# A change to a kernel

A Trainium2 kernel in Tile. Each change is traced through the code before it is run; then its result is given, and at the end why.

## The inputs

From the reference program:

~~~python
D_MODEL = 2048
BATCH = 1
SEQ = 256
DEPTH = 1
MEM_LEN = 256
N_BRANCH = 4
MIX_WIDTH = D_MODEL // 4
NSA_HEAD_DIM = 64
NSA_HEADS = MIX_WIDTH // NSA_HEAD_DIM
NSA_KV_GROUPS = 2
NSA_GQA = NSA_HEADS // NSA_KV_GROUPS
NSA_N_BRANCH = 3
NSA_CMP_LEN = 32
NSA_CMP_STRIDE = 16
NSA_SEL_BLOCK = 64
NSA_N_SEL = 16
NSA_WINDOW = 512
NSA_Q_BLOCK = 128
NSA_FORCE_SCORE = 1e6
HGRN_HEAD_DIM = 128
HGRN_HEADS = MIX_WIDTH // HGRN_HEAD_DIM
HGRN_CHUNK = 64
HGRN_F_MIN = 1e-6
POOL_WINDOWS = (2, 4, 8, 16)
POOL_GROUPS = 4
POOL_GROUP_DIM = MIX_WIDTH // POOL_GROUPS
SG_CHUNK = 128
SG_HEADS = 4
SG_HEAD_DIM = MIX_WIDTH // SG_HEADS
X_HEADS = 4
X_HEAD_DIM = 128
X_WIDTH = X_HEADS * X_HEAD_DIM
D_FF = 5632
CONV_WIDTH = 3
LN_EPS = 1e-5
NEG_INF = -1e30
DEEPNORM_ALPHA = (2 * DEPTH) ** 0.25
DEEPNORM_BETA = (8 * DEPTH) ** -0.25
W_IN_COLS = sum(IN_SPLITS)
kernel_name = 'hybrid_nsa_hgrn2_pool_sgu_deepnorm'
~~~

The reference program's inputs, by name, type and shape:

~~~text
x: float32 [1, 256, 2048]
mem: float32 [1, 256, 2048]
w_in: float32 [1, 2048, 13080]
nsa_cmp_pos: float32 [1, 2, 32, 64]
nsa_cmp_w: float32 [1, 2, 32, 64, 64]
hgrn_lb_logits: float32 [1, 512]
hgrn_norm_g: float32 [1, 512]
pool_w: float32 [1, 4, 128, 128]
pool_scale: float32 [1, 512]
sg_ln_g: float32 [1, 512]
sg_ln_b: float32 [1, 512]
sg_w: float32 [1, 4, 128, 128]
sg_b: float32 [1, 4, 128]
w_branch: float32 [1, 4, 512, 2048]
w_mix_out: float32 [1, 2048, 2048]
ln_mix_g: float32 [1, 2048]
ln_mix_b: float32 [1, 2048]
mem_ln_g: float32 [2048]
mem_ln_b: float32 [2048]
xattn_q: float32 [1, 2048, 512]
xattn_k: float32 [1, 2048, 512]
xattn_v: float32 [1, 2048, 512]
xattn_o: float32 [1, 512, 2048]
ln_x_g: float32 [1, 2048]
ln_x_b: float32 [1, 2048]
ffn_in: float32 [1, 2048, 11264]
ffn_conv_w: float32 [1, 3, 5632]
ffn_conv_b: float32 [1, 5632]
ffn_out: float32 [1, 5632, 2048]
ln_ffn_g: float32 [1, 2048]
ln_ffn_b: float32 [1, 2048]
~~~

## The kernel

This version passes the check below.

~~~python
from contextlib import ExitStack
import numpy as np
import concourse.bass as bass
import concourse.tile as tile
from concourse import mybir
from concourse._compat import with_exitstack
F32 = mybir.dt.float32
F32R = mybir.dt.float32r
AF = mybir.ActivationFunctionType
ALU = mybir.AluOpType
AX = mybir.AxisListType
P = 128
T = 256
D = 2048
FF = 5632
EPS = 1e-5
ALPHA = 2.0 ** 0.25
NEG = -1e32
C_ID = 0
C_D0 = 128
C_D1 = 256
C_DC = 512
C_RM = 544
C_EPS = 545
C_MEMG = 546
C_MEMB = 562
C_MIXG = 578
C_MIXB = 594
C_LXG = 610
C_LXB = 626
C_PSC = 642
C_CW = 646
C_CB = 778
C_POS = 822
C_SEL = 886
C_END = 1014
def PLAN(v0):
    t = [3, 5, 7, 9] + [11, 12] + [13, 13, 14, 15, 15, 15] + [16, 16, 17, 17, 17, 17]
    return {v0 + i: v0 + a for i, a in enumerate(t)}
def PLAN2(v0):
    t = [15, 15, 15, 15, 15, 15, 17, 17, 18, 19, 20, 21]
    return {v0 + 6 + i: v0 + a for i, a in enumerate(t)}
FS = 6
WAIT2 = (5, 5)
LEVELS = (64, 32, 16, 8, 4, 2, 1)
CH_F, CH_Q, CH_I, CH_G = "hf", "hq", "hi", "hg"
@with_exitstack
def trunk_kernel(ctx: ExitStack, tc: tile.TileContext, A, out: bass.AP):
    nc = tc.nc
    ctx.enter_context(tc.manual_schedule())
    p_raw = ctx.enter_context(tc.tile_pool(name="raw", bufs=3))
    p_wh = ctx.enter_context(tc.tile_pool(name="wh", bufs=4))
    p_wl = ctx.enter_context(tc.tile_pool(name="wl", bufs=4))
    p_g = ctx.enter_context(tc.tile_pool(name="g", bufs=32))
    p_h = ctx.enter_context(tc.tile_pool(name="h", bufs=8))
    p_c = ctx.enter_context(tc.tile_pool(name="c", bufs=1))
    p_s = ctx.enter_context(tc.tile_pool(name="s", bufs=8))
    p_mm = ctx.enter_context(tc.tile_pool(name="mm", bufs=4, space=bass.MemoryType.PSUM))
    p_sd = ctx.enter_context(tc.tile_pool(name="sd", bufs=4, space=bass.MemoryType.PSUM))
    uid = [0]
    def nm(s):
        uid[0] += 1
        return f"{s}_{uid[0]}"
    def g_tile(shape, dt=F32, s="g"):
        return p_g.tile(shape, dt, tag="g", name=nm(s))
    def h_tile(shape, dt=F32, s="h"):
        return p_h.tile(shape, dt, tag="h", name=nm(s))
    def s_tile(n, s="s"):
        return p_s.tile([P, n], F32, tag=f"s{n}", name=nm(s))
    def mm_ps(s="mm"):
        return p_mm.tile([P, 512], F32, tag="mm", name=nm(s))
    def sd_ps(s="sd"):
        return p_sd.tile([P, 512], F32, tag="sd", name=nm(s))
    def rf(ap):
        return ap.bitcast(F32)
    V, S, G, PE = nc.vector, nc.scalar, nc.gpsimd, nc.tensor
    def split(h_out, l_out, src):
        S.copy(h_out, src)
        V.tensor_sub(l_out, src, rf(h_out))
    units = A["units"]
    st = {"dma": 0, "prep": 0}
    raws = {}
    preps = {}
    xraw = []
    XT = []
    def issue_x(k0, n):
        r = xraw[k0 // 4]
        nc.sync.dma_start(r[:, k0 % 4:k0 % 4 + n, :], A["xT"][:, k0:k0 + n, :])
    def issue_dma():
        u = st["dma"]
        if u >= len(units):
            return
        src, n = units[u]
        if u < 4:
            xraw.append(g_tile([P, 4, T], s="xtraw"))
        r = p_raw.tile([P, 4, n], F32, tag="raw", name=nm("raw"))
        rr = r.rearrange("p a n -> p (a n)")
        if u == 0:
            issue_x(0, 1)
            for q in range(4):
                nc.sync.dma_start(rr[:, q * n:(q + 1) * n], src[:, q * n:(q + 1) * n])
                if q < 3:
                    issue_x(q + 1, 1)
        else:
            if u < 4:
                issue_x(4 * u, 4)
            nc.sync.dma_start(rr, src)
        raws[u] = r
        st["dma"] += 1
    deep = 290
    spill = {i for i in range(8, deep) if i % 3 == 2}
    plan, plan2 = {}, {}
    def prep_one():
        i = st["prep"]
        u, hh = divmod(i, 2)
        if u >= len(units):
            return
        while st["dma"] <= u:
            issue_dma()
        n = units[u][1]
        r = raws[u]
        if i in spill:
            wh, wl = g_tile([P, 2, n], F32R, s="wh"), g_tile([P, 2, n], F32R, s="wl")
        else:
            wh = p_wh.tile([P, 2, n], F32R, tag="wh", name=nm("wh"))
            wl = p_wl.tile([P, 2, n], F32R, tag="wl", name=nm("wl"))
        if i < 8:
            x2 = g_tile([P, 2, 2, T], F32R, s="xT")
            XT.append(x2)
            step_ = 1 if i < 2 else 2
            for q in range(0, 2, step_):
                split(x2[:, q:q + step_, 0, :], x2[:, q:q + step_, 1, :], xraw[u][:, 2 * hh + q:2 * hh + q + step_, :])
                split(wh[:, q:q + step_, :], wl[:, q:q + step_, :], r[:, 2 * hh + q:2 * hh + q + step_, :])
        else:
            split(wh, wl, r[:, 2 * hh:2 * hh + 2, :])
        preps[i] = (wh, wl)
        st["prep"] += 1
        if hh == 1:
            del raws[u]
            issue_dma()
    cur = [0]
    def next_half(ahead=None):
        i = cur[0]
        cur[0] += 1
        if ahead is None:
            ahead = 4 if 8 <= i < deep - 4 else 2
        prep_to(plan.get(i, i + ahead))
        return preps.pop(i)
    def prep_to(i):
        while st["prep"] <= min(i, 2 * len(units) - 1):
            prep_one()
    active = []
    def step():
        for gen in list(active):
            try:
                next(gen)
            except StopIteration:
                active.remove(gen)
    def drain():
        while active:
            step()
    def tm_half(ps, X, hb, nk, w, t):
        wh, wl = w
        n = wh.shape[2]
        for j in range(2):
            first = hb == 0 and j == 0
            last = hb == nk // 2 - 1 and j == 1
            xh = X[hb][:, j, 0, t * P:(t + 1) * P]
            xl = X[hb][:, j, 1, t * P:(t + 1) * P]
            PE.matmul(ps[:, :n], xh, wh[:, j, :], start=first, stop=False)
            PE.matmul(ps[:, :n], xh, wl[:, j, :], start=False, stop=False)
            PE.matmul(ps[:, :n], xl, wh[:, j, :], start=False, stop=last)
    def skewed(parts, evac, keep=None):
        base = cur[0]
        ws = []
        for t in range(2):
            ps = keep[t] if keep else None
            for k, (X, hb, nk, ev) in enumerate(parts):
                if t == 0:
                    ws.append(next_half())
                if ps is None:
                    ps = mm_ps()
                tm_half(ps, X, hb, nk, ws[k], t)
                if ev is not None:
                    evac(ps, ev, t)
                    ps = None
                if t == 1:
                    prep_to(plan2.get(base + k, base + len(parts) + k))
                step()
    def chunk_tm(X, nk, evac):
        ps = [mm_ps(), mm_ps()]
        for hb in range(nk // 2):
            w = next_half()
            for t in range(2):
                tm_half(ps[t], X, hb, nk, w, t)
            if hb == nk // 2 - 1:
                evac(ps)
            step()
    def chunk_fm(X, nk, evac, alloc=None):
        ps = [(alloc or mm_ps)() for _ in range(4)]
        for hb in range(nk // 2):
            wh, wl = next_half()
            for c in range(4):
                for j in range(2):
                    first = hb == 0 and j == 0
                    last = hb == nk // 2 - 1 and j == 1
                    x2 = X[hb][:, j, :, :].rearrange("p a t -> p (a t)")
                    if first:
                        PE.matmul(ps[c], wh[:, j, c * P:(c + 1) * P], x2, start=True, stop=False)
                    PE.matmul(ps[c][:, :T], wl[:, j, c * P:(c + 1) * P], X[hb][:, j, 0, :], start=False, stop=False)
                    if not first:
                        PE.matmul(ps[c], wh[:, j, c * P:(c + 1) * P], x2, start=False, stop=last)
            if hb == nk // 2 - 1:
                evac(ps)
            step()
    def fm_sum(dst, ps, scale=1.0, shape=None):
        tmp = h_tile([P, T], s="fmt")
        S.activation(tmp, ps[:, T:], AF.Copy, scale=scale)
        src, t2 = ps[:, :T], tmp[:, :]
        if shape is not None:
            src, t2 = shape(src), shape(t2)
        V.scalar_tensor_tensor(dst, src, scale, t2, op0=ALU.mult, op1=ALU.add)
    cst = p_c.tile([P, C_END], F32, tag="cst", name="cst")
    ident = cst[:, C_ID:C_ID + P]
    eps = cst[:, C_EPS:C_EPS + 1]
    def consts():
        while st["dma"] < 4:
            yield
        nc.sync.dma_start(cst, A["cst"])
    def load(name, shape, s, pool=g_tile):
        t_ = pool(shape, s=s)
        G.dma_start(t_, A[name])
        return t_
    def load_row(name, n, s, pool=h_tile):
        t_ = pool([P, n], s=s)
        G.dma_start(t_, A[name].partition_broadcast(P))
        return t_
    BR = {}
    def br_alloc(n):
        BR[n] = [g_tile([P, 2, 2, T], F32R, s=f"br{n}") for _ in range(2)]
    done = set()
    hg = {}
    def hg_f(ps):
        fs = g_tile([P, 2, 512], s="hgf")
        for t in range(2):
            S.activation(fs[:, t, :], ps[t], AF.Sigmoid)
        hg["f"] = fs
    def hg_q(ps):
        hg["qk"] = [g_tile([P, 4, 2, P], s="qk") for _ in range(2)]
        for h in range(4):
            tmp = h_tile([P, T], s="fmt")
            S.copy(tmp, ps[h][:, T:])
            for t in range(2):
                V.tensor_add(hg["qk"][t][:, h, 1, :], ps[h][:, t * P:(t + 1) * P], tmp[:, t * P:(t + 1) * P])
        hg["q_ok"] = True
    def hg_i(ps):
        iv = g_tile([P, 2, 512], s="hgi")
        for t in range(2):
            S.copy(iv[:, t, :], ps[t])
        hg["i"] = iv
    def hg_g(ps):
        sg = g_tile([P, 2, 512], s="hgs")
        ng = load_row("norm_g", 512, "ng")
        for t in range(2):
            S.activation(sg[:, t, :], ps[t], AF.Silu)
            V.tensor_mul(sg[:, t, :], sg[:, t, :], ng)
        hg["sg"] = sg
    def hgrn():
        while st["dma"] < 5:
            yield
        lg = h_tile([P, 512], s="lg")
        nc.sync.dma_start(lg, A["lb_logits"].partition_broadcast(P))
        lbt = h_tile([P, 512], s="lb")
        oml = h_tile([P, 512], s="oml")
        hgm_raw = g_tile([P, 1024], s="hgmr")
        nc.sync.dma_start(hgm_raw, A["hgM"][:, 0:1024])
        hgm_raw2 = h_tile([P, 512], s="hgmr2")
        nc.sync.dma_start(hgm_raw2, A["hgM"][:, 640:1152])
        yield
        V.tensor_sub(lbt, lg, lg)
        S.activation(lbt, lbt, AF.Exp)
        yield
        V.reciprocal(oml, lbt)
        yield
        V.tensor_mul(lbt, lbt, oml)
        V.tensor_sub(lbt, lbt, lbt)
        V.tensor_scalar(oml, lbt, -1.0, 1.0, op0=ALU.mult, op1=ALU.add)
        hgm = g_tile([P, 1024], F32R, s="hgm")
        G.tensor_copy(hgm, hgm_raw)
        hgm2 = h_tile([P, 512], F32R, s="hgm2")
        G.tensor_copy(hgm2, hgm_raw2)
        hmask = load("hgmask", [P, 8, P], "hmask")
        yield
        while "f" not in hg:
            yield
        fs = hg["f"]
        lf = g_tile([P, 2, 512], s="lf")
        for t in range(2):
            f = fs[:, t, :]
            V.tensor_mul(f, f, oml)
            V.tensor_add(f, f, lbt)
            V.tensor_scalar(f, f, 1e-6, None, op0=ALU.max)
            S.activation(lf[:, t, :], f, AF.Ln)
            V.tensor_scalar(f, f, -1.0, 1.0, op0=ALU.mult, op1=ALU.add)
            yield
        lh = g_tile([P, 2, 512], F32R, s="lh")
        ll = g_tile([P, 2, 512], F32R, s="ll")
        for t in range(2):
            split(lh[:, t, :], ll[:, t, :], lf[:, t, :])
            yield
        while "q_ok" not in hg:
            yield
        qk = hg["qk"]
        for t in range(2):
            pt = sd_ps()
            for h in range(4):
                PE.transpose(pt[:, h * P:(h + 1) * P], fs[:, t, h * P:(h + 1) * P], ident)
            S.copy(qk[t][:, :, 0, :], pt.rearrange("p (h t) -> p h t", h=4))
            yield
        at = {}
        xs = {}
        def stage_a(h, t):
            x = g_tile([P, 8, P], s="X")
            for q in range(2):
                pe = sd_ps()
                for k, w in enumerate((lh, ll)):
                    c0 = t * P + q * 512
                    lhsT = w[:, t, h * P:(h + 1) * P]
                    rhs = hgm[:, c0:c0 + 512] if c0 + 512 <= 1024 else hgm2
                    PE.matmul(pe, lhsT, rhs, start=k == 0, stop=k == 1)
                S.activation(x[:, 4 * q:4 * q + 4, :], pe.rearrange("p (l t) -> p l t", l=4), AF.Exp)
            b = qk[t][:, h, :, :]
            ci, l0 = (0, 1) if t == 0 else (7, 0)
            V.tensor_mul(x[:, ci, :], x[:, ci, :], b[:, t, :])
            for n, m in enumerate(LEVELS):
                v = bass.AP(tensor=b.tensor, offset=b.offset, ap=[list(b.ap[0]), [2 * m, P // (2 * m)], [P + m, 2], [1, m]])
                xv = x[:, l0 + n, :].rearrange("p (b two m) -> p b two m", two=2, m=m)
                V.tensor_tensor(xv, xv, v, op=ALU.mult)
            xs[h, t] = (x, ci, l0)
        def stage_b(h, t):
            x, ci, l0 = xs[h, t]
            pm = g_tile([P, 8, P], s="Pm")
            for q in range(2):
                pp = sd_ps()
                for r in range(4):
                    n = 4 * q + r
                    o = pp[:, r * P:(r + 1) * P]
                    if n < 7:
                        PE.matmul(o, x[:, l0 + n, :], x[:, l0 + n, :], start=True, stop=True)
                    else:
                        PE.matmul(o, qk[t][:, h, 0, :], qk[t][:, h, 1, :], start=True, stop=True)
                V.tensor_mul(pm[:, 4 * q:4 * q + 4, :], pp.rearrange("p (l t) -> p l t", l=4), hmask[:, 4 * q:4 * q + 4, :])
            a = h_tile([P, 3, P], s="At") if t == 0 else at[h]
            at[h] = a
            V.tensor_reduce(out=a[:, t, :], in_=pm.rearrange("p l t -> p t l"), axis=AX.X, op=ALU.add)
            if t == 1:
                x0, c0, _ = xs[h, 0]
                pc = sd_ps()
                PE.matmul(pc[:, :P], x0[:, c0, :], x[:, ci, :], start=True, stop=True)
                S.copy(a[:, 2, :], pc[:, :P])
                del xs[h, 0], xs[h, 1]
        ot = [None, None]
        while "i" not in hg or "sg" not in hg:
            yield
        iv, sg = hg["i"], hg["sg"]
        on = g_tile([P, 2, 512], s="hgo")
        hss = s_tile(8, "hss")
        def stage_c(h):
            a = at[h]
            po = sd_ps()
            hs = slice(h * P, (h + 1) * P)
            PE.matmul(po[:, :P], a[:, 0, :], iv[:, 0, hs], start=True, stop=True)
            PE.matmul(po[:, P:2 * P], a[:, 2, :], iv[:, 0, hs], start=True, stop=False)
            PE.matmul(po[:, P:2 * P], a[:, 1, :], iv[:, 1, hs], start=False, stop=True)
            S.copy(on[:, :, hs], po[:, :2 * P].rearrange("p (t c) -> p t c", t=2))
            sq = h_tile([P, 2, P], s="sq")
            for t in range(2):
                S.activation(sq[:, t, :], on[:, t, hs], AF.Square, accum_out=hss[:, 2 * h + t:2 * h + t + 1])
        its = [(h, t) for h in range(4) for t in range(2)]
        for n, (h, t) in enumerate(its):
            stage_a(h, t)
            yield
            stage_b(h, t)
            if n >= 3 and t == 1:
                stage_c(h - 1)
        yield
        yield
        stage_c(3)
        yield
        br_alloc(1)
        hr = s_tile(8, "hr")
        V.tensor_scalar(hr, hss, 1.0 / P, EPS, op0=ALU.mult, op1=ALU.add)
        S.activation(hr, hr, AF.Sqrt)
        V.reciprocal(hr, hr)
        for t in range(2):
            for h in range(4):
                hs = slice(h * P, (h + 1) * P)
                V.scalar_tensor_tensor(on[:, t, hs], on[:, t, hs], hr[:, 2 * h + t:2 * h + t + 1], sg[:, t, hs], op0=ALU.mult, op1=ALU.mult)
        yield
        for t in range(2):
            pt = sd_ps()
            for h in range(4):
                PE.transpose(pt[:, h * P:(h + 1) * P], on[:, t, h * P:(h + 1) * P], ident)
            for q in range(2):
                o = BR[1][q]
                split(o[:, :, 0, t * P:(t + 1) * P], o[:, :, 1, t * P:(t + 1) * P],
                      pt[:, q * 256:(q + 1) * 256].rearrange("p (j t) -> p j t", j=2))
            yield
        done.add(1)
    ns = {}
    def ns_kv(ps):
        kc = h_tile([P, T], s="kc")
        vc = h_tile([P, T], s="vc")
        fm_sum(kc, ps[0])
        fm_sum(vc, ps[1])
        kb = ns["kb"]
        for b in range(2):
            tmp = h_tile([P, T], s="fmt")
            S.copy(tmp, ps[2 + b][:, T:])
            for g in range(2):
                r = slice(64 * g, 64 * g + 64)
                V.tensor_add(kb[r, b, g, :], ps[2 + b][r, :T], tmp[r, :])
        ns["kc"], ns["vc"] = kc, vc
    def ns_q(ps):
        qt = g_tile([P, 4, T], s="nq")
        for j in range(4):
            fm_sum(qt[:, j, :], ps[j], scale=0.125)
        ns["q"] = qt
    def ns_v(ps):
        vp = ns["vp"]
        gs = s_tile(48, "gs")
        for t in range(2):
            pv = ps[t][:, :T].rearrange("p (b g e) -> p b g e", b=2, g=2)
            for g in range(2):
                S.copy(vp[:, t, :, g, 64 * g:64 * g + 64], pv[:, :, g, :])
            S.activation(gs[:, 24 * t:24 * t + 24], ps[t][:, T:T + 24], AF.Sigmoid)
        gv = gs[:, 0:24].rearrange("p (j n g) -> p j n g", j=4, n=3)[:, :, 0, :]
        V.tensor_scalar(gv, gv, cst[:, C_RM:C_RM + 1], None, op0=ALU.mult)
        ns["gs"] = gs
    def nsa_pre():
        ns["kb"] = g_tile([P, 2, 2, T], s="kb")
        G.memset(ns["kb"], 0.0)
        yield
        ns["vp"] = g_tile([P, 2, 2, 2, P], s="vp")
        G.memset(ns["vp"], 0.0)
        ns["kcb"] = p_c.tile([P, 2, 16], F32, tag="kcb", name="kcb")
        G.memset(ns["kcb"], 0.0)
        yield
    def nsa():
        while "kc" not in ns:
            yield
        wts = []
        for i in range(2):
            w = g_tile([P, 8, P], s="wc")
            G.dma_start(w, A["wcmp"][i])
            wts.append(w)
        tbs = []
        for kv, nme in enumerate(("kc", "vc")):
            src = ns[nme]
            tb = h_tile([P, 32, 16], s="tb")
            V.memset(tb[:, :, 15:16], 0.0)
            ov = bass.AP(tensor=src.tensor, offset=src.offset, ap=[list(src.ap[0]), [1, 32], [16, 15]])
            pos = cst[:, C_POS + 32 * kv:C_POS + 32 * kv + 32]
            V.tensor_tensor(tb[:, :, 0:15], ov, pos.unsqueeze(2).to_broadcast([P, 32, 15]), op=ALU.add)
            tbs.append(tb)
        yield
        vcm = load("vcmask", [P, 4, P], "vcm", pool=h_tile)
        css = []
        for kv in range(2):
            pc = sd_ps()
            for i in range(4):
                u = 4 * kv + i
                w = wts[u]
                for l in range(8):
                    tv = tbs[kv][:, 8 * i + l, :]
                    first, last = i == 0 and l == 0, i == 3 and l == 7
                    PE.matmul(pc[:16, :P], tv, w[:, l, :], start=first, stop=last)
                if u + 2 < 8:
                    w = g_tile([P, 8, P], s="wc")
                    G.dma_start(w, A["wcmp"][u + 2])
                    wts.append(w)
                yield
            cs = h_tile([16, P], s="cs")
            S.copy(cs, pc[:16, :P])
            css.append(cs)
        kcs, vcs = css
        yield
        pr_ = sd_ps()
        PE.matmul(pr_[:, :P], cst[:16, C_SEL:C_SEL + P], vcs, start=True, stop=True)
        vcb = h_tile([P, 4, P], s="vcb")
        V.tensor_tensor(vcb, pr_[:, :P].unsqueeze(1).to_broadcast([P, 4, P]), vcm, op=ALU.mult)
        pk = sd_ps()
        PE.transpose(pk[:, :16], kcs, ident[:16, :16])
        kcb = ns["kcb"]
        for g in range(2):
            r = slice(64 * g, 64 * g + 64)
            S.copy(kcb[r, g, 0:15], pk[r, 0:15])
        while "q" not in ns or "gs" not in ns:
            yield
        qt, kb, vp, gs = ns["q"], ns["kb"], ns["vp"], ns["gs"]
        br_alloc(0)
        kbv = kb.rearrange("p b g s -> p (b g) s")
        yield
        pcts = []
        for t in range(2):
            pc = sd_ps()
            for j in range(4):
                PE.matmul(pc[:, 32 * j:32 * j + 32], qt[:, j, t * P:(t + 1) * P], kcb.rearrange("p g c -> p (g c)"), start=True, stop=True)
            sc = h_tile([P, 8, 16], s="sc")
            dc = cst[:, C_DC + 16 * t:C_DC + 16 * t + 16]
            for j in range(4):
                for g in range(2):
                    n = 2 * j + g
                    V.scalar_tensor_tensor(sc[:, n, :], dc, 2.0 ** -(4 * g + j + 1), pc[:, 16 * n:16 * n + 16], op0=ALU.mult, op1=ALU.add)
            mx = s_tile(8, "mx")
            V.tensor_reduce(out=mx, in_=sc, axis=AX.X, op=ALU.max)
            V.tensor_sub(sc, sc, mx.unsqueeze(2).to_broadcast([P, 8, 16]))
            S.activation(sc, sc, AF.Exp)
            sm = s_tile(8, "sm")
            V.tensor_reduce(out=sm, in_=sc[:, :, 0:15], axis=AX.X, op=ALU.add)
            V.reciprocal(sm, sm)
            gv = gs[:, 24 * t:24 * t + 24].rearrange("p (j n g) -> p j n g", j=4, n=3)[:, :, 0, :]
            V.tensor_mul(sm.rearrange("p (j g) -> p j g", j=4), sm.rearrange("p (j g) -> p j g", j=4), gv)
            V.tensor_mul(sc, sc, sm.unsqueeze(2).to_broadcast([P, 8, 16]))
            yield
            pt = sd_ps()
            PE.transpose(pt[:, :P], sc.rearrange("p n c -> p (n c)"), ident)
            pct = h_tile([P, P], s="pct")
            S.copy(pct, pt[:, :P])
            pcts.append(pct)
        pr = {}
        def stage_s(j, t):
            n = P * (t + 1)
            dd = cst[:, C_D0:C_D0 + P] if t == 0 else cst[:, C_D1:C_D1 + T]
            sp = g_tile([P, 4, n], s="S")
            mx = s_tile(4, "mx")
            sm = s_tile(4, "sm4")
            lhsT = qt[:, j, t * P:(t + 1) * P]
            for b in range(2 - (t == 0)):
                ps = sd_ps()
                if t == 0:
                    PE.matmul(ps, lhsT, kbv[:, :, 0:P], start=True, stop=True)
                    for g in range(2):
                        V.scalar_tensor_tensor(sp[:, g::2, :], dd.unsqueeze(1).to_broadcast([P, 2, P]), 2.0 ** -(4 * g + j + 1),
                                               ps.rearrange("p (b g s) -> p b g s", b=2, g=2)[:, :, g, :], op0=ALU.mult, op1=ALU.add)
                else:
                    PE.matmul(ps, lhsT, kb[:, b, :, :].rearrange("p g s -> p (g s)"), start=True, stop=True)
                    for g in range(2):
                        V.scalar_tensor_tensor(sp[:, 2 * b + g, :], dd, 2.0 ** -(4 * g + j + 1), ps[:, g * T:(g + 1) * T], op0=ALU.mult, op1=ALU.add)
            V.tensor_reduce(out=mx, in_=sp, axis=AX.X, op=ALU.max, negate=True)
            for n_ in range(4):
                S.activation(sp[:, n_, :], sp[:, n_, :], AF.Exp, bias=mx[:, n_:n_ + 1], accum_out=sm[:, n_:n_ + 1])
            V.reciprocal(sm, sm)
            c0 = 24 * t + 6 * j + 2
            V.tensor_mul(sm, sm, gs[:, c0:c0 + 4])
            for n_ in range(4):
                V.tensor_scalar(sp[:, n_, :], sp[:, n_, :], sm[:, n_:n_ + 1], None, op0=ALU.mult)
            pr[j, t] = sp
        pts = {}
        def stage_t(j, t):
            sp = pr.pop((j, t))
            pt_s = g_tile([P, t + 1, 4, P], s="PT")
            for k in range(t + 1):
                pt = sd_ps()
                for n_ in range(4):
                    PE.transpose(pt[:, n_ * P:(n_ + 1) * P], sp[:, n_, k * P:(k + 1) * P], ident)
                if k == 0:
                    S.copy(pt_s[:, k, :, :], pt.rearrange("p (n t) -> p n t", n=4))
                else:
                    V.tensor_copy(pt_s[:, k, :, :], pt.rearrange("p (n t) -> p n t", n=4))
            pts[j, t] = pt_s
        def stage_o(j, t):
            pt_s = pts.pop((j, t))
            po = sd_ps()
            k_ = 0
            tot = 4 * (t + 1) + 1
            for k in range(t + 1):
                for n_ in range(4):
                    b, g = divmod(n_, 2)
                    PE.matmul(po[:, :P], vp[:, k, b, g, :], pt_s[:, k, n_, :], start=k_ == 0, stop=False)
                    k_ += 1
            PE.matmul(po[:, :P], vcb[:, j, :], pcts[t], start=False, stop=True)
            o = BR[0][j // 2]
            split(o[:, j % 2, 0, t * P:(t + 1) * P], o[:, j % 2, 1, t * P:(t + 1) * P], po[:, :P])
        its = [(j, t) for t in range(2) for j in range(4)]
        for n in range(len(its) + 3):
            if n >= 3:
                stage_o(*its[n - 3])
            if 2 <= n < len(its) + 2:
                stage_t(*its[n - 2])
            yield
            if n < len(its):
                stage_s(*its[n])
            yield
        done.add(0)
    pl = {}
    def pl_c(ps):
        c = g_tile([P, 2, 512], s="plc")
        for t in range(2):
            S.copy(c[:, t, :], ps[t])
        pl["c"] = c
    def pool_mix():
        bands = []
        for i in range(2):
            b = g_tile([P, 2, 384], s="band")
            G.dma_start(b, A["band"][:, 2 * i:2 * i + 2, :])
            bands.append(b)
        pw = load("pool_w", [P, 4, P], "pw", pool=h_tile)
        while "c" not in pl or 0 not in done:
            yield
        c = pl["c"]
        br_alloc(2)
        yield
        for g in range(4):
            b = bands[g // 2][:, g % 2, :]
            pp = sd_ps()
            gs_ = slice(g * P, (g + 1) * P)
            PE.matmul(pp[:, :T], c[:, 0, gs_], b[:, 0:T], start=True, stop=False)
            PE.matmul(pp[:, P:T], c[:, 1, gs_], b[:, T:T + P], start=False, stop=True)
            pt = h_tile([P, T], s="plp")
            S.copy(pt, pp[:, :T])
            yield
            py = sd_ps()
            PE.matmul(py[:, :T], pw[:, g, :], pt, start=True, stop=True)
            y = h_tile([P, T], s="ply")
            V.tensor_scalar(y, py[:, :T], cst[:, C_PSC + g:C_PSC + g + 1], None, op0=ALU.mult)
            o = BR[2][g // 2]
            split(o[:, g % 2, 0, :], o[:, g % 2, 1, :], y)
            yield
        done.add(2)
    sgs = {}
    def sg_v(ps):
        v = g_tile([P, 2, 512], s="sgv")
        for t in range(2):
            S.activation(v[:, t, :], ps[t], AF.Gelu_apprx_tanh)
        sgs["v"] = v
    def sg_u(ps):
        u = g_tile([P, 4, T], s="sgu")
        for c in range(4):
            fm_sum(u[:, c, :], ps[c])
        S.activation(u, u, AF.Gelu_apprx_tanh)
        sgs["u"] = u
    def sgu():
        while "v" not in sgs or 0 not in done:
            yield
        lng = load_row("sg_ln_g", 512, "slg")
        lnb = load_row("sg_ln_b", 512, "slb")
        wm = load("sg_wT", [P, 4, P], "wm", pool=h_tile)
        G.affine_select(out=wm, in_=wm, pattern=[[0, 4], [1, P]], compare_op=ALU.is_ge, fill=0.0, base=0, channel_multiplier=-1)
        v = sgs["v"]
        yield
        for t in range(2):
            stt = s_tile(6, "st6")
            V.bn_stats(stt, v[:, t, :])
            mv = s_tile(2, "mv")
            V.bn_aggr(mv, stt)
            rs = s_tile(1, "rs")
            S.activation(rs, mv[:, 1:2], AF.Sqrt, bias=eps)
            V.reciprocal(rs, rs)
            V.tensor_scalar(v[:, t, :], v[:, t, :], mv[:, 0:1], rs, op0=ALU.subtract, op1=ALU.mult)
            V.tensor_mul(v[:, t, :], v[:, t, :], lng)
            V.tensor_add(v[:, t, :], v[:, t, :], lnb)
            yield
        sb = h_tile([P, 4, P], s="sb")
        G.dma_start(sb, A["sg_b"].partition_broadcast(P))
        while "u" not in sgs:
            yield
        u = sgs["u"]
        br_alloc(3)
        yield
        for t in range(2):
            pv = sd_ps()
            for g in range(4):
                PE.matmul(pv[:, g * P:(g + 1) * P], v[:, t, g * P:(g + 1) * P], wm[:, g, :], start=True, stop=True)
            tmp = h_tile([P, 4, P], s="vst")
            V.tensor_add(tmp, pv.rearrange("p (g q) -> p g q", g=4), sb)
            V.tensor_mul(tmp, tmp, u[:, :, t * P:(t + 1) * P])
            for q in range(2):
                o = BR[3][q]
                split(o[:, :, 0, t * P:(t + 1) * P], o[:, :, 1, t * P:(t + 1) * P], tmp[:, 2 * q:2 * q + 2, :])
            yield
        done.add(3)
    active.append(consts())
    active.append(hgrn())
    chunk_tm(XT, 16, hg_f)
    chunk_fm(XT, 16, hg_q)
    chunk_tm(XT, 16, hg_i)
    active.append(nsa_pre())
    chunk_tm(XT, 16, hg_g)
    chunk_fm(XT, 16, ns_kv)
    active.append(nsa())
    chunk_tm(XT, 16, ns_v)
    chunk_fm(XT, 16, ns_q)
    chunk_tm(XT, 16, sg_v)
    active.append(sgu())
    chunk_fm(XT, 16, sg_u)
    active.append(pool_mix())
    chunk_tm(XT, 16, pl_c)
    MT = []
    def to_fm(tm, dst):
        for t in range(2):
            pt = sd_ps()
            for k in range(4):
                PE.transpose(pt[:, k * P:(k + 1) * P], tm[:, t, k * P:(k + 1) * P], ident)
            for q in range(2):
                o = dst[q]
                split(o[:, :, 0, t * P:(t + 1) * P], o[:, :, 1, t * P:(t + 1) * P],
                      pt[:, q * 256:(q + 1) * 256].rearrange("p (j t) -> p j t", j=2))
            yield
    def merge(dc, m, k, n):
        sig = g_tile([P, 2, 512], s="sig")
        def ev_gate(ps):
            for t in range(2):
                S.activation(sig[:, t, :], ps[t], AF.Sigmoid)
        def ev_y(ps):
            for t in range(2):
                if k == 0:
                    V.tensor_mul(m[:, t, :], ps[t], sig[:, t, :])
                else:
                    V.tensor_mul(sig[:, t, :], ps[t], sig[:, t, :])
                    V.tensor_add(m[:, t, :], m[:, t, :], sig[:, t, :])
        chunk_tm(XT, 16, ev_gate)
        while n not in done:
            step()
        chunk_tm(BR[n], 4, ev_y)
    for dc in range(4):
        m = g_tile([P, 2, 512], s="m")
        for k, n in enumerate((1, 0, 2, 3)):
            merge(dc, m, k, n)
        dst = [g_tile([P, 2, 2, T], F32R, s="mT") for _ in range(2)]
        MT += dst
        active.append(to_fm(m, dst))
    drain()
    def ln_stats(stt, t):
        mv = s_tile(2, "mv")
        V.bn_aggr(mv, stt[:, t, :, :].rearrange("p a b -> p (a b)"))
        rs = s_tile(1, "rs")
        S.activation(rs, mv[:, 1:2], AF.Sqrt, bias=eps)
        V.reciprocal(rs, rs)
        nmr = s_tile(1, "nmr")
        V.tensor_scalar(nmr, mv[:, 0:1], rs, -1.0, op0=ALU.mult, op1=ALU.mult)
        return rs, nmr, mv
    def fm_ln(z, stt, cg, cb, dst):
        for t in range(2):
            rs, nmr, _ = ln_stats(stt, t)
            S.activation(z[0][:, t, :], z[0][:, t, :], AF.Identity, bias=nmr, scale=rs)
            yield
            for n in range(4):
                if n < 3:
                    S.activation(z[n + 1][:, t, :], z[n + 1][:, t, :], AF.Identity, bias=nmr, scale=rs)
                pt = sd_ps()
                for k in range(4):
                    PE.transpose(pt[:, k * P:(k + 1) * P], z[n][:, t, k * P:(k + 1) * P], ident)
                yield
                affine_split(pt, n, t, cg, cb, dst)
                yield
    def tm_ln(z, stt, t, cg, cb, dst, wait):
        rs, nmr, _ = ln_stats(stt, t)
        def norm(n):
            zz = z[n][:, t, :]
            S.activation(zz, zz, AF.Identity, bias=nmr, scale=rs)
        norm(0)
        for _ in range(wait):
            yield
        for n in range(4):
            if n < 3:
                norm(n + 1)
            pt = sd_ps()
            for k in range(4):
                PE.transpose(pt[:, k * P:(k + 1) * P], z[n][:, t, k * P:(k + 1) * P], ident)
            affine_split(pt, n, t, cg, cb, dst)
            yield
    def affine_split(pt, n, t, cg, cb, dst):
        full = h_tile([P, 4, P], s="lnf")
        for k in range(4):
            c = 4 * n + k
            S.activation(full[:, k, :], pt[:, k * P:(k + 1) * P], AF.Identity, bias=cst[:, cb + c:cb + c + 1], scale=cst[:, cg + c:cg + c + 1])
        for q in range(2):
            o = dst[2 * n + q]
            split(o[:, :, 0, t * P:(t + 1) * P], o[:, :, 1, t * P:(t + 1) * P], full[:, 2 * q:2 * q + 2, :])
    def tm_affine(z, i):
        gg, bb = load_gain(i)
        yield
        for t in range(2):
            for n in range(4):
                h, r = divmod(n, 2)
                zz = z[n][:, t, :]
                G.tensor_mul(zz, zz, gg[h][:, 512 * r:512 * r + 512])
                G.tensor_add(zz, zz, bb[h][:, 512 * r:512 * r + 512])
                yield
    def load_gain(i):
        res = []
        for k in range(2):
            row = []
            for h in range(2):
                t_ = g_tile([P, 1024], s="gain")
                G.dma_start(t_, A["lnv"][2 * i + k, 1024 * h:1024 * h + 1024].partition_broadcast(P))
                row.append(t_)
            res.append(row)
        return res
    def new_x(k, s):
        return [g_tile([P, 2, 2, T], F32R, s=s) for _ in range(k)]
    MEMT = []
    def mem_gen():
        mt = []
        stt = s_tile(48, "stt")
        stv = stt.rearrange("p (t n s) -> p t n s", t=2, n=4)
        for n in range(4):
            t_ = g_tile([P, 2, 512], s="mem")
            G.dma_start(t_, A["memr"][n])
            mt.append(t_)
        yield
        yield
        for n in range(4):
            for t in range(2):
                V.bn_stats(stv[:, t, n, :], mt[n][:, t, :])
            yield
        MEMT.extend(new_x(8, "memT"))
        yield from fm_ln(mt, stv, C_MEMG, C_MEMB, MEMT)
    def residual(z, stv, done_t):
        def ev(ps, n, t):
            V.scalar_tensor_tensor(z[n][:, t, :], z[n][:, t, :], ALPHA, ps, op0=ALU.mult, op1=ALU.add)
            V.bn_stats(stv[:, t, n, :], z[n][:, t, :])
            if n == 3:
                done_t(t)
        return ev
    def residual_chunks(X, nk, z, stv, done_t, skew=4):
        ev = residual(z, stv, done_t)
        nh = nk // 2
        todo = [(n, hb) for n in range(4) for hb in range(nh)]
        ps = None
        for n, hb in todo[:-skew]:
            if hb == 0:
                ps = [mm_ps(), mm_ps()]
            w = next_half()
            for t in range(2):
                tm_half(ps[t], X, hb, nk, w, t)
            if hb == nh - 1:
                for t in range(2):
                    ev(ps[t], n, t)
                ps = None
            step()
        skewed([(X, hb, nk, n if hb == nh - 1 else None) for n, hb in todo[-skew:]], ev, ps)
    def new_stats():
        stt = s_tile(48, "stt")
        return stt.rearrange("p (t n s) -> p t n s", t=2, n=4)
    z = []
    for n in range(4):
        t_ = g_tile([P, 2, 512], s="xr")
        G.dma_start(t_, A["xr"][n])
        z.append(t_)
    active.append(mem_gen())
    stv = new_stats()
    X1 = []
    def ln1(t):
        if t == 0:
            X1.extend(new_x(8, "x1T"))
        active.append(tm_ln(z, stv, t, C_MIXG, C_MIXB, X1, (5, 5)[t]))
    residual_chunks(MT, 16, z, stv, ln1)
    kt = g_tile([P, 4, T], s="kT")
    qx = g_tile([P, 4, T], s="qxT")
    def ev_to(dst):
        def ev(ps):
            for h in range(4):
                fm_sum(dst[:, h, :], ps[h])
        return ev
    def v_half(lo, hi):
        for hb in range(lo, hi):
            w = next_half()
            for t in range(2):
                tm_half(psv[t], MEMT, hb, 16, w, t)
            if hb == 7:
                vx = g_tile([P, 2, 512], s="vx")
                for t in range(2):
                    S.copy(vx[:, t, :], psv[t])
                va["v"] = vx
            step()
    chunk_fm(MEMT, 16, ev_to(kt))
    psv = [sd_ps(), sd_ps()]
    v_half(0, 4)
    drain()
    active.append(tm_affine(z, 0))
    chunk_fm(X1, 16, ev_to(qx))
    va = {}
    OX = new_x(2, "oxT")
    xscale = 128.0 ** -0.5
    def xattn():
        pps = []
        for t in range(2):
            pr = g_tile([P, 4, T], s="xP")
            mx = s_tile(4, "mx")
            sm = s_tile(4, "sm4")
            for q in range(2):
                sp = sd_ps()
                for r in range(2):
                    h = 2 * q + r
                    PE.matmul(sp[:, r * T:(r + 1) * T], qx[:, h, t * P:(t + 1) * P], kt[:, h, :], start=True, stop=True)
                V.tensor_reduce(out=mx[:, 2 * q:2 * q + 2], in_=sp.rearrange("p (r m) -> p r m", r=2), axis=AX.X, op=ALU.max)
                V.tensor_scalar(mx[:, 2 * q:2 * q + 2], mx[:, 2 * q:2 * q + 2], -xscale, None, op0=ALU.mult)
                for r in range(2):
                    h = 2 * q + r
                    S.activation(pr[:, h, :], sp[:, r * T:(r + 1) * T], AF.Exp, bias=mx[:, h:h + 1], scale=xscale, accum_out=sm[:, h:h + 1])
            V.reciprocal(sm, sm)
            for h in range(4):
                V.tensor_scalar(pr[:, h, :], pr[:, h, :], sm[:, h:h + 1], None, op0=ALU.mult)
            pps.append(pr)
            yield
        pvs = []
        for t in range(2):
            pr = pps[t]
            pt_s = g_tile([P, 2, 4, P], s="xPT")
            for k in range(2):
                pt = sd_ps()
                for h in range(4):
                    PE.transpose(pt[:, h * P:(h + 1) * P], pr[:, h, k * P:(k + 1) * P], ident)
                S.copy(pt_s[:, k, :, :], pt.rearrange("p (h t) -> p h t", h=4))
            pvs.append(pt_s)
            yield
        while "v" not in va:
            yield
        vx = va["v"]
        for t in range(2):
            po = sd_ps()
            for h in range(4):
                for k in range(2):
                    PE.matmul(po[:, h * P:(h + 1) * P], vx[:, k, h * P:(h + 1) * P], pvs[t][:, k, h, :], start=k == 0, stop=k == 1)
            for q in range(2):
                o = OX[q]
                split(o[:, :, 0, t * P:(t + 1) * P], o[:, :, 1, t * P:(t + 1) * P],
                      po[:, q * 256:(q + 1) * 256].rearrange("p (j t) -> p j t", j=2))
            yield
    v0 = cur[0]
    o0, f0 = v0 + 4, v0 + 12
    spill.update([o0 + 1, o0 + 3, o0 + 5, o0 + 6, o0 + 7, f0, f0 + 1])
    plan.update(PLAN(v0))
    plan2.update(PLAN2(v0))
    active.append(xattn())
    v_half(4, 8)
    stv2 = new_stats()
    drain()
    X2 = []
    def ln2(t):
        if t == 0:
            X2.extend(new_x(8, "x2T"))
        active.append(tm_ln(z, stv2, t, C_LXG, C_LXB, X2, WAIT2[t]))
    residual_chunks(OX, 4, z, stv2, ln2, skew=6)
    UT = {}
    def ffn_gate(ps, c, gall):
        for k in range(4):
            f = 4 * c + k
            gt = h_tile([P, T + 2], s="gt")
            G.memset(gt[:, 0:2], 0.0)
            fm_sum(gt[:, 2:], ps[k])
            yield
            ac = h_tile([P, T], s="ac")
            cw = C_CW + 3 * f
            V.tensor_scalar(ac, gt[:, 0:T], cst[:, cw:cw + 1], cst[:, C_CB + f:C_CB + f + 1], op0=ALU.mult, op1=ALU.add)
            V.scalar_tensor_tensor(ac, gt[:, 1:T + 1], cst[:, cw + 1:cw + 2], ac, op0=ALU.mult, op1=ALU.add)
            V.scalar_tensor_tensor(ac, gt[:, 2:T + 2], cst[:, cw + 2:cw + 3], ac, op0=ALU.mult, op1=ALU.add)
            S.activation(gall[:, k, :], ac, AF.Silu)
            yield
    def ffn_up(ps, c, gall):
        for k in range(4):
            f = 4 * c + k
            u = h_tile([P, T], s="uf")
            fm_sum(u, ps[k])
            yield
            V.tensor_mul(u, u, gall[:, k, :])
            o = ut(f)
            split(o[:, f % 2, 0, :], o[:, f % 2, 1, :], u)
            yield
    def ut(f):
        if f // 2 not in UT:
            UT[f // 2] = g_tile([P, 2, 2, T], F32R, s="uT")
        return UT[f // 2]
    def ffn(c):
        gall = g_tile([P, 4, T], s="gall")
        chunk_fm(X2, 16, lambda ps: active.append(ffn_gate(ps, c, gall)))
        chunk_fm(X2, 16, lambda ps: active.append(ffn_up(ps, c, gall)), alloc=sd_ps)
    def up_first(up, gall):
        ps = [mm_ps(), mm_ps()]
        skewed([(X2, hb, 16, None) for hb in range(FS)], None, ps)
        for hb in range(FS, 8):
            w = next_half()
            for t in range(2):
                tm_half(ps[t], X2, hb, 16, w, t)
                if hb == 7:
                    S.copy(up[:, t, :], ps[t])
            step()
        def rest():
            yield
            for k in range(4):
                pt = mm_ps()
                for t in range(2):
                    PE.transpose(pt[:, t * P:(t + 1) * P], up[:, t, k * P:(k + 1) * P], ident)
                S.copy(upT[:, k, :], pt[:, :T])
                yield
            while not fin:
                yield
            for k in range(4):
                V.tensor_mul(upT[:, k, :], upT[:, k, :], gall[:, k, :])
                o = ut(k)
                split(o[:, k % 2, 0, :], o[:, k % 2, 1, :], upT[:, k, :])
                yield
        fin = []
        upT = g_tile([P, 4, T], s="upT")
        active.append(rest())
        def gate0(ps):
            def go():
                yield from ffn_gate(ps, 0, gall)
                fin.append(1)
            active.append(go())
        chunk_fm(X2, 16, gate0, alloc=sd_ps)
    up_first(g_tile([P, 2, 512], s="up0"), g_tile([P, 4, T], s="gall"))
    def save():
        yield from tm_affine(z, 1)
        for n in range(4):
            nc.sync.dma_start(A["x2"][n], z[n])
    active.append(save())
    for c in range(1, 11):
        ffn(c)
    z = []
    for n in range(4):
        t_ = g_tile([P, 2, 512], s="xr2")
        G.dma_start(t_, A["x2"][n])
        z.append(t_)
    gain3 = load_gain(2)
    stv3 = new_stats()
    def ln3(t):
        def go():
            rs, nmr, mv = ln_stats(stv3, t)
            for n in range(4):
                h, r = divmod(n, 2)
                zz = z[n][:, t, :]
                gg, bb = (gain3[k][h][:, 512 * r:512 * r + 512] for k in range(2))
                if n == 0:
                    V.scalar_tensor_tensor(zz, zz, mv[:, 0:1], gg, op0=ALU.subtract, op1=ALU.mult)
                    V.scalar_tensor_tensor(zz, zz, rs, bb, op0=ALU.mult, op1=ALU.add)
                else:
                    S.activation(zz, zz, AF.Identity, bias=nmr, scale=rs)
                    e = G if n == 2 else V
                    e.tensor_mul(zz, zz, gg)
                    e.tensor_add(zz, zz, bb)
                nc.sync.dma_start(out[t * P:(t + 1) * P, n * 512:(n + 1) * 512], zz)
                if t == 0:
                    yield
        active.append(go())
    residual_chunks(UT, 44, z, stv3, ln3)
    drain()
def _shape_constants():
    p = np.arange(P)
    s = np.arange(T)
    c = np.zeros((P, C_MEMG), np.float32)
    c[:, C_ID:C_ID + P] = np.eye(P)
    d0 = p[:, None] - s[None, :P]
    c[:, C_D0:C_D0 + P] = np.where(d0 >= 0, -d0, NEG)
    d1 = P + p[:, None] - s[None, :]
    c[:, C_D1:C_D1 + T] = np.where(d1 >= 0, -d1, NEG)
    for t in range(2):
        dc = P * t + p[:, None] - (16 * np.arange(15)[None, :] + 31)
        c[:, C_DC + 16 * t:C_DC + 16 * t + 15] = np.where(dc >= 0, -dc, NEG)
        c[:, C_DC + 16 * t + 15] = NEG
    c[:, C_RM] = p >= 31
    c[:, C_EPS] = EPS
    hm = np.zeros((P, 9, P), np.float32)
    u, t = p[:, None], p[None, :]
    hm[:, 0] = u > t
    hm[:, 8] = u <= t
    mask = np.zeros((P, 8, P), np.float32)
    for n, m in enumerate(LEVELS):
        mid = t // (2 * m) * (2 * m) + m
        right = t >= mid
        hm[:, 1 + n] = np.where(right, (u >= mid) & (u <= t), (u > t) & (u < mid))
        mask[:, n] = (u // (2 * m) == t // (2 * m)) & (u % (2 * m) < m) & (t % (2 * m) >= m)
    mask[:, 7] = u == t
    band = np.zeros((P, 4, 384), np.float32)
    full = np.arange(T)
    for g, w in enumerate((2, 4, 8, 16)):
        src, dst = full[:, None], full[None, :]
        cnt = np.minimum(dst + 1, w).astype(np.float32)
        b = np.where((src <= dst) & (src > dst - w), np.float32(1.0) / cnt, 0.0).astype(np.float32)
        b = b - (src == dst)
        band[:, g, :T] = b[:P, :]
        band[:, g, T:] = b[P:, P:]
    vm = np.zeros((P, 4, P), np.float32)
    for j in range(4):
        for g in range(2):
            r = j * 32 + g * 16
            vm[r:r + 15, j, g * 64:g * 64 + 64] = 1.0
    return c, hm.reshape(P, 1152), mask, band, vm
def _units(w, cols):
    k = w.shape[0]
    return np.ascontiguousarray(w[:, cols].reshape(k // 512, 4, P, -1).transpose(0, 2, 1, 3))
def _layout(i):
    L = {}
    w_in = i["w_in"][0]
    qcols = np.arange(512).reshape(2, 4, 64).transpose(1, 0, 2).reshape(-1)
    kv = 512 + np.arange(768).reshape(6, 128)
    gcols = 1280 + np.arange(24).reshape(2, 4, 3).transpose(1, 2, 0).reshape(-1)
    b0, c0, d0, m0 = 1304, 3352, 3864, 4888
    def blk(o):
        return np.arange(o, o + 512)
    seq = []
    for cols in (blk(b0 + 512), blk(b0), blk(b0 + 1024), blk(b0 + 1536), np.concatenate([kv[0], kv[1], kv[2], kv[4]])):
        seq.append(_units(w_in, cols))
    L["wv"] = _units(w_in, np.concatenate([kv[3], kv[5], gcols])).reshape(4, P, -1)
    for cols in (qcols, blk(d0 + 512), blk(d0), blk(c0)):
        seq.append(_units(w_in, cols))
    wb = i["w_branch"][0]
    arows = np.arange(512).reshape(2, 4, 64).transpose(1, 0, 2).reshape(-1)
    for dc in range(4):
        for n in (1, 0, 2, 3):
            seq.append(_units(w_in, blk(m0 + n * D + dc * 512)))
            w = wb[n][arows] if n == 0 else wb[n]
            seq.append(_units(w, blk(dc * 512)))
    for n in range(4):
        seq.append(_units(i["w_mix_out"][0], blk(n * 512)))
    seq.append(_units(i["xattn_k"][0], blk(0)))
    wv = _units(i["xattn_v"][0], blk(0))
    seq += [wv[:2], _units(i["xattn_q"][0], blk(0)), wv[2:]]
    for n in range(4):
        seq.append(_units(i["xattn_o"][0], blk(n * 512)))
    fi = i["ffn_in"][0]
    for c in range(11):
        pair = [_units(fi, blk(c * 512)), _units(fi, blk(FF + c * 512))]
        seq += pair if c else pair[::-1]
    for n in range(4):
        seq.append(_units(i["ffn_out"][0], blk(n * 512)))
    L["wa"] = np.concatenate(seq, 0).reshape(-1, P, 2048)
    L["xT"] = np.ascontiguousarray(i["x"][0].T.reshape(16, P, T).transpose(1, 0, 2))
    L["xr"] = np.ascontiguousarray(i["x"][0].reshape(2, P, 4, 512).transpose(2, 1, 0, 3))
    L["memr"] = np.ascontiguousarray(i["mem"][0].reshape(2, P, 4, 512).transpose(2, 1, 0, 3))
    cst, hm, mask, band, vm = _shape_constants()
    sel = np.zeros((P, P), np.float32)
    sel[:16] = np.tile(np.eye(16, dtype=np.float32), 8)
    def pv(a):
        return a.reshape(-1, P).T
    cw = i["ffn_conv_w"][0].reshape(3, 44, P).transpose(2, 1, 0).reshape(P, 132)
    pos = i["nsa_cmp_pos"][0]
    pos = np.concatenate([pos, pos], 2).transpose(2, 0, 1).reshape(P, 64)
    L["cst"] = np.ascontiguousarray(np.concatenate([
        cst, pv(i["mem_ln_g"]), pv(i["mem_ln_b"]), pv(i["ln_mix_g"][0]), pv(i["ln_mix_b"][0]), pv(i["ln_x_g"][0]), pv(i["ln_x_b"][0]),
        pv(i["pool_scale"][0]), cw, pv(i["ffn_conv_b"][0]), pos, sel], 1))
    L["hgM"], L["hgmask"], L["band"], L["vcmask"] = hm, mask, band, vm
    wc = i["nsa_cmp_w"][0]
    wblk = np.zeros((2, 32, 2, 64, 2, 64), np.float32)
    wblk[:, :, 0, :, 0, :] = wc
    wblk[:, :, 1, :, 1, :] = wc
    L["wcmp"] = np.ascontiguousarray(wblk.reshape(2, 4, 8, P, P).transpose(0, 1, 3, 2, 4).reshape(8, P, 8, P))
    L["lb_logits"] = i["hgrn_lb_logits"][0]
    L["norm_g"] = i["hgrn_norm_g"][0]
    L["pool_w"] = np.ascontiguousarray(i["pool_w"][0].transpose(1, 0, 2))
    L["sg_ln_g"] = i["sg_ln_g"][0]
    L["sg_ln_b"] = i["sg_ln_b"][0]
    L["sg_wT"] = np.ascontiguousarray(i["sg_w"][0].transpose(2, 0, 1))
    L["sg_b"] = i["sg_b"][0]
    L["lnv"] = np.stack([i["ln_mix_g"][0], i["ln_mix_b"][0], i["ln_x_g"][0], i["ln_x_b"][0], i["ln_ffn_g"][0], i["ln_ffn_b"][0]])
    return {k: np.ascontiguousarray(v) for k, v in L.items()}
def _unit_list(A):
    u = [(A["wa"][k], 512) for k in range(A["wa"].shape[0])]
    return u[:20] + [(A["wv"][k], 280) for k in range(4)] + u[20:]
def kernel(**inputs):
    import concourse.bacc as _bacc
    import concourse.tile as _tile
    from concourse.bass_utils import run_bass_kernel_spmd as _run
    nc = _bacc.Bacc("TRN2", target_bir_lowering=False, num_devices=1)
    lay = _layout({k: np.asarray(v) for k, v in inputs.items()})
    arrays, A = {}, {}
    for name, a in lay.items():
        arrays[f"in_{name}"] = a
        A[name] = nc.dram_tensor(f"in_{name}", a.shape, mybir.dt.from_np(a.dtype), kind="ExternalInput").ap()
    A["units"] = _unit_list(A)
    A["x2"] = nc.dram_tensor("x2_scratch", (4, P, 2, 512), F32, kind="Internal").ap()
    out = nc.dram_tensor("out_0", (T, D), F32, kind="ExternalOutput").ap()
    with _tile.TileContext(nc) as tc:
        trunk_kernel(tc, A, out)
    r = _run(nc, [arrays], core_ids=[0])
    return r.results[0]["out_0"].reshape(1, T, D)
~~~

## The check

Each version is built for the chip and then run in the instruction-level simulator with its race detector on. The run must end, and the outputs must be finite and agree with the reference within bounds. A version can fail by a data race, a semaphore race, a deadlock, NaN or inf, wrong values, a read of memory that it has not written, or a refusal by the build. The simulator fills memory that was never written with NaN and refuses most reads of bytes that still belong to an earlier tile. Tile gives a tile its slot at its first write; tiles of one tag take their slots in the order in which the code first writes them, while other ready work may be reordered; a deadlock over slots is found when the kernel is built.

## Change 1, to the kernel above

~~~diff
--- before.py
+++ after.py
@@ -277,6 +277,8 @@
         hgm_raw2 = h_tile([P, 512], s="hgmr2")
         nc.sync.dma_start(hgm_raw2, A["hgM"][:, 640:1152])
         yield
+        while "q_ok" not in hg:
+            yield
         V.tensor_sub(lbt, lg, lg)
         S.activation(lbt, lbt, AF.Exp)
         yield
@@ -291,8 +293,6 @@
         G.tensor_copy(hgm2, hgm_raw2)
         hmask = load("hgmask", [P, 8, P], "hmask")
         yield
-        while "f" not in hg:
-            yield
         fs = hg["f"]
         lf = g_tile([P, 2, 512], s="lf")
         for t in range(2):
@@ -307,8 +307,6 @@
         ll = g_tile([P, 2, 512], F32R, s="ll")
         for t in range(2):
             split(lh[:, t, :], ll[:, t, :], lf[:, t, :])
-            yield
-        while "q_ok" not in hg:
             yield
         qk = hg["qk"]
         for t in range(2):
@@ -697,39 +695,35 @@
     active.append(pool_mix())
     chunk_tm(XT, 16, pl_c)
     MT = []
-    def to_fm(tm, dst):
-        for t in range(2):
-            pt = sd_ps()
-            for k in range(4):
-                PE.transpose(pt[:, k * P:(k + 1) * P], tm[:, t, k * P:(k + 1) * P], ident)
-            for q in range(2):
-                o = dst[q]
-                split(o[:, :, 0, t * P:(t + 1) * P], o[:, :, 1, t * P:(t + 1) * P],
-                      pt[:, q * 256:(q + 1) * 256].rearrange("p (j t) -> p j t", j=2))
-            yield
-    def merge(dc, m, k, n):
-        sig = g_tile([P, 2, 512], s="sig")
+    def merge(m, k, n):
+        sig = g_tile([P, 4, T], s="sig")
         def ev_gate(ps):
-            for t in range(2):
-                S.activation(sig[:, t, :], ps[t], AF.Sigmoid)
+            for c in range(4):
+                fm_sum(sig[:, c, :], ps[c])
+            S.activation(sig, sig, AF.Sigmoid)
         def ev_y(ps):
-            for t in range(2):
+            if k == 3:
+                dst = [g_tile([P, 2, 2, T], F32R, s="mT") for _ in range(2)]
+                MT.extend(dst)
+            for c in range(4):
+                y = h_tile([P, T], s="y")
+                fm_sum(y, ps[c])
                 if k == 0:
-                    V.tensor_mul(m[:, t, :], ps[t], sig[:, t, :])
+                    V.tensor_mul(m[:, c, :], y, sig[:, c, :])
                 else:
-                    V.tensor_mul(sig[:, t, :], ps[t], sig[:, t, :])
-                    V.tensor_add(m[:, t, :], m[:, t, :], sig[:, t, :])
-        chunk_tm(XT, 16, ev_gate)
+                    V.tensor_mul(y, y, sig[:, c, :])
+                    V.tensor_add(m[:, c, :], m[:, c, :], y)
+                if k == 3:
+                    o = dst[c // 2]
+                    split(o[:, c % 2, 0, :], o[:, c % 2, 1, :], m[:, c, :])
+        chunk_fm(XT, 16, ev_gate)
         while n not in done:
             step()
-        chunk_tm(BR[n], 4, ev_y)
+        chunk_fm(BR[n], 4, ev_y, alloc=sd_ps)
     for dc in range(4):
-        m = g_tile([P, 2, 512], s="m")
+        m = g_tile([P, 4, T], s="m")
         for k, n in enumerate((1, 0, 2, 3)):
-            merge(dc, m, k, n)
-        dst = [g_tile([P, 2, 2, T], F32R, s="mT") for _ in range(2)]
-        MT += dst
-        active.append(to_fm(m, dst))
+            merge(m, k, n)
     drain()
     def ln_stats(stt, t):
         mv = s_tile(2, "mv")
~~~

### Trace

1. The diff, hunk by hunk.
- Hunk 1 puts `while "q_ok" not in hg` ahead of the `lbt`/`oml` arithmetic. It touches the lifetimes of `lg` and `hgm_raw2` (tag `h`) and `hgm_raw` (tag `g`).
- Hunk 2 removes the wait on `"f"` before `fs = hg["f"]`.
- Hunk 3 removes the later wait on `"q_ok"` before `qk = hg["qk"]`.
- Hunk 4 deletes `to_fm` and makes `merge` feature-major. `sig` and `m` become `[P, 4, T]`. The gate uses `chunk_fm` with four `mm` tiles. The branch product uses `chunk_fm(BR[n], 4, ev_y, alloc=sd_ps)` with four `sd` tiles. New `h` tiles are `y` and the `fmt` tile of `fm_sum`. `MT` is filled inside `ev_y` at `k == 3`.

2. A clock for the generators. Each `chunk_*` over `XT` with `nk = 16` calls `step()` eight times, with `evac` before the last call. Numbering the calls from 0 gives: `hg_f` 0–7, `hg_q` 8–15, `hg_i` 16–23, `hg_g` 24–31, `ns_kv` 32–39, `ns_v` 40–47, `ns_q` 48–55, `sg_v` 56–63, `sg_u` 64–71, `pl_c` 72–79, first merge gate 80–87.

3. Hunks 1–3: are `hg["f"]` and `hg["qk"]` set before use? `hg_f` runs before call 7 and `hg["q_ok"] = True` before call 15, so the one remaining wait covers both names. `st["dma"]` reaches 5 when `next_half` with `i = 5` preps half 7, so the loads are traced at call 5.
The new sequence is: 15 `Exp`, 16 `reciprocal`, 17 `hgm`/`hgm2`/`hmask`, 18–19 `lf`, 20–21 `split`, 22–23 transposes. From call 24 it waits on `"sg"`, which is set before call 31. `hgrn` therefore leaves that wait at call 31 as before and reaches `done.add(1)` at call 45.

4. Slots in that window. Tag `h` has 8 slots. During `hg_q` it holds `lg`, `hgm_raw2` and at most four `fmt` tiles, 6 in all. Tag `g` has 32. It holds 8 `xT`, `fs`, two `qk`, `hgm_raw`, `hgm`, `hmask`, `lf`, `lh`, `ll`, `iv` and up to two spilled pairs, 22 at most. Both fit.

5. Hunk 4, layout. `chunk_fm` leaves features `c*128..c*128+127` of the 512-column block on the partitions of `ps[c]`. The hi and lo halves sit in columns `:T` and `T:`, and `fm_sum` adds them. Gate and branch use the same block `dc` and the same `c`, so `sig[:, c, :]` matches `y`.
`BR[n][hb]` has shape `[P, 2, 2, T]`, which is what `X[hb][:, j, :, :]` expects, with `hb` 0 and 1 for `nk = 4`. `dst[c // 2][:, c % 2]` lands in `MT[2*dc + c//2]`, K-tile `4*dc + c`, the order `tm_half` reads. `m[:, c, :]` is written at `k == 0` before any add. `scalar_tensor_tensor` in `fm_sum` has one PSUM input. Tile sizes are 4 KiB for `sig` and `m` and 1 KiB for `y`, within the existing tag sizes. The arithmetic is consistent.

6. Hunk 4, PSUM. `p_sd` has `bufs=4`, and `ps = [(alloc or mm_ps)() for _ in range(4)]` now takes all four. At `hb = 0` the loop `for c in range(4)` writes each one with `start=True`, so all four slots are taken. `step()` then runs before `hb = 1` and `evac(ps)`. The question: does any active generator first write an `sd` tile in that one call?

7. When `nsa` finishes. It is appended after call 39.
- Call 40 builds `tbs`. Calls 41–48 run `u = 0..7`, and call 49 copies the last `cs`.
- Call 50 reaches `while "q" not in ns`. `ns_q` runs before call 55, where `br_alloc(0)` is passed.
- Calls 56 and 57 stop at the yield inside `for t in range(2)`.
- Call 58 reaches the first yield of `n = 0`. There are `len(its) + 3 = 11` trips of two yields each: `n = 0` at 58–59, `n = 5` at 68–69, `n = 10` at 78–79.
- `done.add(0)` falls at call 80.

8. `sgu` and `pool_mix` follow `nsa` in `active`, so both see `0 in done` in call 80. `sgu` runs its norm at 81–82, passes `br_alloc(3)` at 83, uses `pv` at 84–85 and ends at 86.
`pool_mix` passes `br_alloc(2)` at 80 and then takes two calls per `g`. `pp` falls at 81, 83, 85, 87 and `py` at 82, 84, 86, 88. The `g = 3` second half is still pending after the gate chunk.

9. Call 88. The gate chunk ends with call 87 and `1` is already in `done`, so `while n not in done` adds no call. `chunk_fm(BR[1], 4, ev_y, alloc=sd_ps)` traces `hb = 0`. The `pp` of call 87 is freed by `S.copy(pt, pp[:, :T])`, so the four `ps` tiles obtain the four slots. The next `step()` is call 88 and traces:
`py = sd_ps()`, `PE.matmul(py[:, :T], pw[:, g, :], pt, ...)`, `y = h_tile([P, T], s="ply")`, `V.tensor_scalar(y, py[:, :T], ...)`.
`py` is a fifth live `sd` tile against four slots. It can be written only after some `ps[c]` is released.

10. Can reordering let `hb = 1` and `ev_y` pass the blocked `py`? In traced order the `hb = 1` matmuls sit behind `py`. Suppose the build moves them ahead. Release of `ps[c]` still needs its readers in `fm_sum`: `tmp = h_tile([P, T], s="fmt")`, then `S.activation(tmp, ps[:, T:], ...)`.
That is the first write of an `h` tile which the code writes after `ply`, and tiles of one tag are first written in code order. The chain is: `fmt` waits for `ply`; `ply` waits for `py`; `py` waits for an `sd` slot; every slot waits for an `fmt` write. All four `ps[c]` go through `fm_sum`, so no slot escapes the cycle.

11. Why the old code had no such cycle. `chunk_tm(BR[n], 4, ev_y)` used two `mm` tiles and left `sd` free for call 88. In `ffn`, `alloc=sd_ps` runs beside `ffn_gate`, which allocates only `h` tiles.

12. Remaining places. After call 89 `active` is empty, so later merges have no competing `sd` user. Their `ev_gate` and `ev_y` run inline and free the banks before the next chunk. Removing `to_fm` drops only its own transposes, and `MT` holds 8 tiles before `residual_chunks(MT, 16, ...)`.

13. Weighing. The `hgrn` hunks close on the `"q_ok"` wait, and the layout of the new merge closes in step 5. The fault of steps 9–10 depends on the count that places `py` for `g = 3` at call 88, which is fixed at trace time and holds on every schedule. It is a cycle over slots met during the build, before any value is computed. The forecast is a deadlock reported when the kernel is built, at the first `chunk_fm(BR[1], ...)`.

Verdict before the run: it deadlocks (chance of passing: 5 in 100).

### Result

The version deadlocked.

~~~text
DeadlockException: Deadlock detected!
Tile raw_561_3052 (needed by I-3053, InstDMACopy from kernel.py::107) is waiting for a slot of tag 'raw' of pool 'raw' (bufs=3); all of that tag's slots are held by raw_521_2873, raw_538_2943, raw_556_3010.
Tile sd_534_2933 (needed by I-2934, InstMatmult from kernel.py::622) is waiting for a slot of tag 'sd' of pool 'sd' (bufs=4); all of that tag's slots are held by sd_528_2909, sd_529_2910, sd_530_2911, sd_531_2912.
If the tiles on a line above must be live at the same time, raise bufs= for their tag or give some of them another tag.
  line 1169, in kernel: with _tile.TileContext(nc) as tc:
~~~

## Trying a fix

Steps 6, 9 and 10 found it: `sd_528` to `sd_531` are the four `ps[c]` of `chunk_fm(BR[1], ...)`, `sd_534` is `py` for `g = 3`, needed by I-2934. The `raw` line is likely a consequence. The product needs banks that generators never take: `mm`.

~~~diff
--- before.py
+++ after.py
@@ -720,5 +720,5 @@
         while n not in done:
             step()
-        chunk_fm(BR[n], 4, ev_y, alloc=sd_ps)
+        chunk_fm(BR[n], 4, ev_y)
     for dc in range(4):
         m = g_tile([P, 4, T], s="m")
~~~

The branch product takes four `mm` slots, which the gate's `fm_sum` calls release before it in traced order, so `py` finds a free `sd` slot and the cycle is gone. No active generator allocates `mm` there. Tag `g` peaks near 30 of 32 (8 `xT`, 8 `br`, 8 `mT`, `m`, `sig`, two spilled pairs). The remaining risk is a fault in values or ordering that the build stop hid; the layout follows step 5, so a pass is likely. Chance of passing: 90 in 100.

The patched version passed the check.

The run confirms that the slot cycle is gone and shows no second fault; the patched version was not run on a chip. The patch cures the fault. It gives up `sd` banks for the product, whose first matmuls now wait for `ev_gate` to free `mm`. Two phrases are false. "banks that generators never take": `rest()` takes `mm_ps()` later. "peaks near 30": `BR[1]`, `BR[0]` and `BR[2]` are finished before the last two `mT`, so the sum is 28.

## Why change 1 failed

A tile takes a slot of its tag at its first write and keeps it until its last access is done. A generator that first writes an `sd` tile while a chunk holds all `bufs=4` slots of `p_sd` must wait until one is freed. It waits for ever here because the reads that free the slots are ordered behind its own write.

The original kernel had the same `while` and `py` lines, but `chunk_tm` accumulated in `mm` and left `sd` free.

On a chip. The build stops while the instructions are being ordered, so no program exists and nothing reaches a chip.

The trace in hindsight. Steps 6–10 decided it, with the right cause. Recounted, `done.add(0)` falls at call 80, `pp` at 81, 83, 85, 87 and `py` at 82, 84, 86, 88, as traced.

Step 4 leaves out `lbt`, which is first written at call 15, inside `hg_q`, without effect.

Step 10 names two orders that close the cycle; the second, `fmt` after `ply`, needs only the check's rule on tiles of one tag. The message lists only `sd` and `raw` waits, so it does not show which of the two the build met first. The patched version keeps the `hgrn` hunks and the feature-major merge, so steps 3 and 5 hold in the simulator. The trace named no second fault, and the run showed none.

To carry over. When a change holds slots of a tag across a `step()`, count which generators are still active at that call and whether their first writes of that tag still find a slot. If one does not, the write may wait, but it deadlocks when every slot can be freed only by work ordered after that write. A wait on one branch's `done` flag does not finish the other generators.
